# A change to a kernel

A Trainium2 kernel in Tile for eight cores. Each change is traced through the code before it is run; then its result is given, and at the end why.

## The inputs

From the reference program:

~~~python
D_MODEL = 1024
BATCH = 1
SEQ = 512
DEPTH = 2
N_BRANCH = 4
BRANCH_W = D_MODEL // 2
N_GROUPS = 4
GROUP_W = BRANCH_W // N_GROUPS
POOL_WINDOWS = (2, 4, 8, 16)
CONV_K = 31
SHORT_K = 3
CHUNK = 128
N_PIECES = 12
N_BRANCH_COLS = N_PIECES * BRANCH_W
IN_COLS = N_BRANCH_COLS + N_BRANCH * D_MODEL
RMS_EPS = 1e-6
LN_EPS = 1e-5
kernel_name = "hybrid_gated_parallel_mixers"
_first_inputs = setup_float32
_narrow_inputs = setup_float32
~~~

The reference program's inputs, by name, type and shape, before any split over the cores:

~~~text
x: bfloat16 [1, 512, 1024]
norm_g: bfloat16 [2, 1024]
w_in: bfloat16 [2, 1024, 10240]
pool_w: bfloat16 [2, 4, 128, 128]
pool_scale: bfloat16 [2, 512]
conv_w: bfloat16 [2, 31, 512]
conv_b: bfloat16 [2, 512]
conv_ln_g: bfloat16 [2, 512]
conv_ln_b: bfloat16 [2, 512]
sgu_ln_g: bfloat16 [2, 512]
sgu_ln_b: bfloat16 [2, 512]
sgu_w: bfloat16 [2, 4, 128, 128]
sgu_b: bfloat16 [2, 4, 128]
sc_w: bfloat16 [2, 3, 512]
w_branch: bfloat16 [2, 4, 512, 1024]
w_o: bfloat16 [2, 1024, 1024]
final_g: bfloat16 [1024]
~~~

## The kernel

This version passes the check below.

~~~python
import contextlib
import ml_dtypes
import numpy as np
import concourse.bass as bass
from concourse import mybir
BF = mybir.dt.bfloat16
F32 = mybir.dt.float32
I32 = mybir.dt.int32
ALU = mybir.AluOpType
ACTF = mybir.ActivationFunctionType
C8 = ("core_a", "core_b", "hbm")
G4 = ("core_a", "core_b")
GROUPS = [list(range(8))]
WINDOWS = (2, 4, 8, 16)
DEPTH, KT, H, NR, TJ = 2, 8, 256, 8, 32
RS = -0.3125
def input_shard_spec():
    return {
        "pool_w": (None, G4, None, "hbm"),
        "pool_scale": (None, C8),
        "conv_w": (None, None, C8),
        "conv_b": (None, C8),
        "conv_ln_g": (None, C8),
        "conv_ln_b": (None, C8),
        "sgu_ln_g": (None, C8),
        "sgu_ln_b": (None, C8),
        "sgu_w": (None, G4, None, None),
        "sgu_b": (None, G4, None),
        "sc_w": (None, None, C8),
    }
def pool_tables():
    s = np.arange(128)[:, None]
    t = np.arange(128)[None, :]
    out = np.zeros((4, 128, 384), np.float32)
    for g, win in enumerate(WINDOWS):
        d = t - s
        band = ((d >= 0) & (d < win)).astype(np.float32)
        eye = (d == 0).astype(np.float32)
        out[g, :, 0:128] = band / np.minimum(t + 1, win) - eye
        out[g, :, 128:256] = band / win - eye
        d2 = t + 128 - s
        out[g, :, 256:384] = ((d2 >= 0) & (d2 < win)).astype(np.float32) / win
    return out.astype(ml_dtypes.bfloat16)
def kernel(tc, ins, outs):
    nc = tc.nc
    V, S, P, PE, SY = nc.vector, nc.scalar, nc.gpsimd, nc.tensor, nc.sync
    dep = mybir.DependencyInfo(mybir.DependencyClass.Sync, mybir.DependencyReason.DATA)
    ptab = nc.inline_tensor(pool_tables(), name="pooltab")
    eye_np = np.concatenate([np.eye(128), np.tile(np.eye(64), (2, 1)), np.tile(np.eye(32), (4, 4)), np.triu(np.ones((128, 128)))], 1)
    etab = nc.inline_tensor(eye_np.astype(ml_dtypes.bfloat16), name="eyetab")
    with contextlib.ExitStack() as st:
        cst = st.enter_context(tc.sbuf_pool(name="cst", bufs=1))
        wp = st.enter_context(tc.sbuf_pool(name="wts", bufs=1))
        wk = st.enter_context(tc.sbuf_pool(name="wk", bufs=2))
        pp = st.enter_context(tc.psum_pool(name="pp", bufs=2))
        X = [cst.tile([128, 2, 1024], BF, name=f"X{hf}") for hf in range(2)]
        def xload(eng, hf, tt):
            eng.dma_start(out=X[hf][:, tt, :], in_=ins["x"][0, hf * H + tt * 128:hf * H + (tt + 1) * 128, :])
        for tt, eng in ((0, SY), (1, S)):
            for h in range(2):
                eng.dma_start(out=X[0][:, tt, h * 512:(h + 1) * 512], in_=ins["x"][0, tt * 128:(tt + 1) * 128, h * 512:(h + 1) * 512])
        eyes = cst.tile([128, 448], BF, name="eyes")
        S.dma_start(out=eyes[:, 0:192], in_=etab[:, 0:192])
        eye, eye2, tri = eyes[:, 0:128], eyes[:, 128:192], eyes[:, 320:448]
        pid = SY.partition_id()
        grp = pid // 2
        side = pid % 2
        warm = cst.tile([128, 1], F32, name="warm")
        V.memset(warm[:], 0.0)
        S.activation(warm[:], warm[:], ACTF.Sqrt)
        epsr = cst.tile([128, 1], F32, name="epsr")
        V.memset(epsr[:], RS * RS * 1e-6)
        ngr = cst.tile([16, 128], BF, name="ngr")
        S.dma_start(out=ngr[:], in_=ins["norm_g"].rearrange("l (e p) -> (l e) p", p=128))
        PS = cst.tile([20, DEPTH, 128], BF, name="PS")
        V.memset(PS[:], 0.0)
        P.dma_start(out=PS[16:17, :, 0:64], in_=ins["conv_ln_g"].rearrange("(o l) c -> o l c", o=1))
        P.dma_start(out=PS[16:17, :, 64:128], in_=ins["sgu_ln_g"].rearrange("(o l) c -> o l c", o=1))
        P.dma_start(out=PS[17:18, :, 0:64], in_=ins["conv_ln_b"].rearrange("(o l) c -> o l c", o=1))
        P.dma_start(out=PS[17:18, :, 64:128], in_=ins["pool_scale"].rearrange("(o l) c -> o l c", o=1))
        fgN = cst.tile([128, 256], BF, name="fgN")
        blk = cst.tile([128, 128], F32, name="blk")
        epsc = cst.tile([128, 1], F32, name="epsc")
        V.memset(epsc[:], 0.25e-6)
        wrm = cst.tile([128, 256], BF, name="wrm")
        V.memset(wrm[:], 0.0)
        one1 = cst.tile([1, 64], BF, name="one1")
        V.memset(one1[:], 1.0)
        wdma = []
        gate = []
        depth = [3]
        def wload(out, in_):
            i = SY.dma_start(out=out, in_=in_)
            while gate:
                tc.add_manual_dep(i.ins, gate.pop().name, dep, reason="behind this send")
            if len(wdma) >= depth[0]:
                tc.add_manual_dep(i.ins, wdma[-depth[0]].ins.name, dep, reason="pace")
            wdma.append(i)
        W = [{} for _ in range(DEPTH)]
        ptile = cst.tile([128, 384], BF, name="ptile")
        xo = cst.tile([128, 2, 256], BF, name="xo")
        def piece(l, i):
            return ins["w_in"][l, :, i * 512:(i + 1) * 512].rearrange("(k p) c -> p k c", p=128)[:, :, bass.ds(pid * 64, 64)]
        PAIRS = {1: (3, 10), 0: (2, 9), 2: (4, 7), 3: (11, 1), 4: (8, 5)}
        def load_T(l, T):
            W[l][T] = wp.tile([128, KT, 128], BF, name=f"w{l}_{T}")
            for hi in range(2):
                wload(W[l][T][:, :, hi * 64:(hi + 1) * 64], piece(l, PAIRS[T][hi]))
        def load_tm(l):
            W[l]["tm"] = wp.tile([128, KT, 192], BF, name=f"wtm{l}")
            wload(W[l]["tm"][:, :, 0:64], piece(l, 6))
            wload(W[l]["tm"][:, :, 64:192], ins["w_in"][l, :, 0:512].rearrange("(k p) c -> p k c", p=128)[:, :, bass.ds(grp * 128, 128)])
        def branch(q):
            return side * 2 + 1 if q == 0 else (1 - side) * 2
        def load_rest(l):
            w = W[l]
            w["g"] = [wp.tile([128, KT, 256], BF, name=f"wg{l}_{q}") for q in range(2)]
            w["b"] = wp.tile([128, NR, 256], BF, name=f"wb{l}")
            for q in range(2):
                for h in range(2):
                    wload(w["g"][q][:, h * 4:(h + 1) * 4, :],
                          ins["w_in"][l, h * 512:(h + 1) * 512, 6144:10240].rearrange("(k p) c -> p k c", p=128)
                          [:, :, bass.ds(branch(q) * 1024 + grp * 256, 256)])
            for q in range(2):
                wload(w["b"][q * 64:(q + 1) * 64, :, :],
                      ins["w_branch"][l].rearrange("n (r p) d -> p (n r) d", p=64)
                      [:, bass.ds(branch(q) * NR, NR), bass.ds(grp * 256, 256)])
        def load_o(l):
            w = W[l]
            w["o"] = wp.tile([128, KT, 1024], BF, name=f"wo{l}")
            for q in range(KT):
                wload(w["o"][:, q, :], ins["w_o"][l, q * 128:(q + 1) * 128, :])
            if l == 0:
                for g in range(4):
                    SY.dma_start(out=xo[g * TJ:(g + 1) * TJ, :, :],
                                 in_=ins["x"][0].rearrange("(h q) d -> q h d", h=2)[bass.ds(pid * TJ, TJ), :, g * 256:(g + 1) * 256])
        load_T(0, 1)
        SY.dma_start(out=PS[0:16, :, 0:64], in_=ins["conv_w"][:, 0:31:2, :].rearrange("l k c -> k l c"))
        SY.dma_start(out=PS[1:16, :, 64:128], in_=ins["conv_w"][:, 1:31:2, :].rearrange("l k c -> k l c"))
        for row, lo, k in ((18, 64, 0), (18, 0, 1), (19, 64, 2)):
            P.dma_start(out=PS[row:row + 1, :, lo:lo + 64], in_=ins["sc_w"][:, k:k + 1, :].rearrange("l k c -> k l c"))
        load_T(0, 0)
        load_T(0, 2)
        xload(SY, 1, 0)
        xload(SY, 1, 1)
        cbt = cst.tile([128, DEPTH, 64], BF, name="cbt")
        SY.dma_start(out=cbt[:], in_=ins["conv_b"].rearrange("(o l) c -> o l c", o=1).to_broadcast([128, DEPTH, 64]))
        load_T(0, 3)
        load_tm(0)
        SY.dma_start(out=ptile[:], in_=ptab[bass.ds(grp, 1), :, :].rearrange("o s t -> (o s) t"))
        load_T(0, 4)
        pwt = cst.tile([128, DEPTH, 64], BF, name="pwt")
        SY.dma_start(out=pwt[:], in_=ins["pool_w"][:, 0].rearrange("l c d -> c l d"))
        SY.dma_start(out=eyes[:, 192:448], in_=etab[:, 192:448])
        bbt = cst.tile([128, DEPTH, 64], BF, name="bbt")
        SY.dma_start(out=bbt[:], in_=ins["sgu_ln_b"].rearrange("(o l) c -> o l c", o=1).to_broadcast([128, DEPTH, 64]))
        wst = cst.tile([128, DEPTH, 128], BF, name="wst")
        SY.dma_start(out=wst[:], in_=ins["sgu_w"][:, 0].rearrange("l t s -> t l s"))
        sbt = cst.tile([1, DEPTH, 128], BF, name="sbt")
        SY.dma_start(out=sbt[:], in_=ins["sgu_b"].rearrange("l o t -> o l t"))
        fgB = cst.tile([128, 256], BF, name="fgB")
        for g in range(4):
            SY.dma_start(out=fgB[g * TJ:(g + 1) * TJ, :], in_=ins["final_g"][g * 256:(g + 1) * 256].rearrange("(o c) -> o c", o=1).to_broadcast([TJ, 256]))
        load_rest(0)
        load_o(0)
        def rsqrt(x, shape, tag, out):
            y0 = wk.tile(shape, F32, name=f"nr_y{tag}")
            a = wk.tile(shape, F32, name=f"nr_a{tag}")
            b = wk.tile(shape, F32, name=f"nr_b{tag}")
            q = wk.tile(shape, F32, name=f"nr_q{tag}")
            V.tensor_scalar(y0[:].bitcast(I32), x.bitcast(I32), -0.5, float(0x5F3759DF), ALU.mult, ALU.add)
            yield
            V.tensor_tensor(a[:], y0[:], y0[:], ALU.mult)
            yield
            V.tensor_tensor(b[:], a[:], x, ALU.mult)
            yield
            V.scalar_tensor_tensor(q[:], b[:], -4.2, b[:], ALU.add, ALU.mult)
            yield
            V.scalar_tensor_tensor(a[:], q[:], 7.0, b[:], ALU.add, ALU.mult)
            yield
            V.scalar_tensor_tensor(out, a[:], -7.0, y0[:], ALU.add, ALU.mult)
            yield
        dests, order = {}, []
        nosync = mybir.DependencyInfo(mybir.DependencyClass.NoSync, mybir.DependencyReason.DATA)
        def open_cc(key, dst):
            dests[key] = dst
        def send(key, src, **pat):
            dst = dests[key]
            with tc.collective(replica_groups=GROUPS, shared_outs=[dst], sems=1, stream=key[0]) as cc:
                inc = cc.remote_dma_broadcast_einops(dst, src, remote_sem=cc.sems[0], **pat)
                cc.wait_inc(cc.sems[0], inc, acquire=[dst])
            trig = cc.last_trigger.ins
            if order:
                tc.add_manual_dep(trig, order[-1].name, nosync, reason="send order")
            order.append(trig)
        def interleave(*gens):
            gens = list(gens)
            while gens:
                for g in list(gens):
                    try:
                        next(g)
                    except StopIteration:
                        gens.remove(g)
        def ahead(n, g):
            for _ in range(n):
                next(g)
            return g
        def run(gen):
            for _ in gen:
                pass
        HT = {}
        XR = [cst.tile([128, 256], F32, name=f"xr{hf}") for hf in range(2)]
        ngS = cst.tile([128, 16], F32, name="ngS")
        prm = [{} for _ in range(DEPTH)]
        def normT():
            pn = pp.tile([128, 16], BF, tag="tm", bufs=1, name="pn")
            PE.transpose(pn[:], ngr[:], eye[0:16, 0:16])
            V.tensor_scalar(ngS[:], pn[:], RS, None, ALU.mult)
        fn = {}
        def warm_up(n):
            pw = pp.tile([128, 512], F32, tag="bo", bufs=2, name="pw")
            for _ in range(n):
                PE.matmul(pw[:, 0:256], wrm[:, 0:128], wrm[:], start=True, stop=True)
        def first_sq(hf, tt):
            if tt == 0:
                fn[hf] = wk.tile([128, 2], F32, name="ms0")
            junk = wk.tile([128, 1024], BF, name="junk")
            S.activation(junk[:], X[hf][:, tt, :], ACTF.Square, scale=1.0 / 32.0, accum_out=fn[hf][:, tt:tt + 1])
        def first_norm(hf):
            fn[hf] = ms = wk.tile([128, 2], F32, name="ms0")
            for tt in range(2):
                ab = [wk.tile([128, 1], F32, name=f"ab{q}") for q in range(2)]
                ja = wk.tile([128, 512], BF, name="ja")
                S.activation(ja[:], X[hf][:, tt, 0:512], ACTF.Square, scale=1.0 / 32.0, accum_out=ab[0][:])
                jb = wk.tile([128, 512], BF, name="jb")
                half = X[hf][:, tt, 512:1024]
                V.scalar_tensor_tensor(jb[:], half, 1.0 / 1024.0, half, ALU.mult, ALU.mult, accum_out=ab[1][:])
                V.tensor_tensor(ms[:, tt:tt + 1], ab[0][:], ab[1][:], ALU.add)
        def first_scale(hf):
            ms = fn[hf]
            r0 = wk.tile([128, 2], F32, name="r0")
            dg = wk.tile([128, 2, 128], BF, name="dg")
            if hf == 0:
                sq = wk.tile([128, 2], F32, name="sq0")
                for tt in range(2):
                    S.activation(sq[:, tt:tt + 1], ms[:, tt:tt + 1], ACTF.Sqrt, scale=RS * RS, bias=epsr[:])
                    V.reciprocal(r0[:, tt:tt + 1], sq[:, tt:tt + 1])
                    V.tensor_scalar(dg[:, tt, :], eye, r0[:, tt:tt + 1], -1.0, ALU.mult, ALU.mult)
                S.activation(warm[:], warm[:], ACTF.Silu)
            else:
                me = wk.tile([128, 2], F32, name="me0")
                V.tensor_scalar(me[:], ms[:], 1e-6, None, ALU.add)
                run(rsqrt(me[:], [128, 2], "i", r0[:]))
                for tt in range(2):
                    V.tensor_scalar(dg[:, tt, :], eye, r0[:, tt:tt + 1], None, ALU.mult)
            fn[hf] = dg
        def first_T(hf):
            dg = fn[hf]
            HT[0, hf] = wk.tile([128, KT, NR, TJ], BF, name=f"hT{hf}")
            hv = HT[0, hf][:].rearrange("p e r j -> p e (r j)")
            pts = [pp.tile([128, 2, 256], F32, tag="bo" if q % 2 else "zz", bufs=2, name="pt") for q in range(4)]
            for tt in range(2):
                for q in range(4):
                    for e in range(2):
                        PE.matmul(pts[q][:, e, tt * 128:(tt + 1) * 128], X[hf][:, tt, (2 * q + e) * 128:(2 * q + e + 1) * 128], dg[:, tt, :],
                                  start=True, stop=True)
            for q in range(4):
                for e in range(2):
                    g = ngS[:, 2 * q + e:2 * q + e + 1]
                    if q % 2 == 0:
                        V.tensor_scalar(hv[:, 2 * q + e, :], pts[q][:, e, :], g, None, ALU.mult)
                    else:
                        S.activation(hv[:, 2 * q + e, :], pts[q][:, e, :], ACTF.Copy, scale=g)
        def derive_conv(l):
            d = prm[l]
            pv = pp.tile([128, 20], BF, tag="zz", bufs=2, name="pv")
            PE.transpose(pv[:], PS[:, l, :], eye[0:20, 0:20])
            d["vf"] = cst.tile([128, 3], F32, name=f"vf{l}")
            V.memset(d["vf"][0:64, 2:3], 1.0)
            V.tensor_copy(d["vf"][64:128, 2:3], pv[64:128, 17:18])
            V.tensor_scalar(d["vf"][:, 0:1], pv[:, 16:17], RS, None, ALU.mult)
            V.tensor_copy(d["vf"][:, 1:2], pv[:, 17:18])
            cw = cst.tile([128, 18], BF, name=f"cw{l}")
            V.tensor_scalar(cw[:, 0:16], pv[:, 0:16], 0.5, None, ALU.mult)
            V.tensor_copy(cw[:, 16:18], pv[:, 18:20])
            d["D"] = cst.tile([128, 18, 64], BF, name=f"D{l}")
            for eng, lo, hi in ((P, 0, 6), (V, 6, 18)) if l == 0 else ((V, 0, 18),):
                eng.tensor_tensor(d["D"][:, lo:hi, :], cw[:, lo:hi].unsqueeze(2).to_broadcast([128, hi - lo, 64]),
                                  eye2.unsqueeze(1).to_broadcast([128, hi - lo, 64]), ALU.mult)
            d["cb"] = cbt[:, l, :]
            d["pw"] = pwt[:, l, :]
        def derive_sgu(l):
            d = prm[l]
            pw_ = pp.tile([128, 128], BF, tag="zz", bufs=2, name="pw_")
            PE.transpose(pw_[:], wst[:, l, :], eye)
            d["wsT"] = cst.tile([128, 128], BF, name=f"wsT{l}")
            V.tensor_tensor(d["wsT"][:], pw_[:], tri, ALU.mult)
        def derive_R(l):
            d = prm[l]
            pr = pp.tile([128, 128], F32, tag="zz", bufs=2, name="pr")
            PE.matmul(pr[64:128, :], bbt[:, l, :], d["wsT"][:], start=True, stop=False)
            PE.matmul(pr[64:128, :], one1[:], sbt[:, l, :], start=False, stop=True)
            d["R"] = cst.tile([128, 128], F32, name=f"R{l}")
            V.tensor_copy(d["R"][64:128, :], pr[64:128, :])
        state = {}
        def proj(l, hf, out, wt):
            hT = HT[l, hf]
            for k in range(KT):
                PE.matmul(out.rearrange("p (r j) -> p r j", j=TJ), wt[:, k, :], hT[:, k, :, :], start=(k == 0), stop=(k == KT - 1))
        def T_tile(name):
            return pp.tile([128, 512], F32, tag="T", bufs=3, name=name)
        def zz(shape, name, dt=F32):
            return pp.tile(shape, dt, tag="zz", bufs=2, name=name)
        def open_a(l, hf):
            s = state[l, hf] = {}
            s["YV"] = wk.tile([128, 2, 2, 64], F32, name="YV")
            s["bs"] = wk.tile([128, 4, 6], F32, name="bs")
            s["bg"] = wk.tile([128, NR, 4, 6], F32, name=f"bg{hf}")
            open_cc(("c1", l, hf), s["bg"][:].rearrange("p r a b -> p r (a b)"))
            s["ZG"] = wk.tile([128, NR, H], BF, name="ZG")
            open_cc(("c2", l, hf), s["ZG"][:])
            s["ZS"] = wk.tile([128, 4, 2, H], BF, name="ZS")
        def open_b(l, hf):
            s = state[l, hf]
            s["MR"] = wk.tile([128, NR, 2, TJ], BF, name="MR")
            open_cc(("c4", l, hf), s["MR"][:])
            if l + 1 < DEPTH:
                HT[l + 1, hf] = wk.tile([128, KT, NR, TJ], BF, name=f"hT{hf}")
                open_cc(("c5", l, hf), HT[l + 1, hf][:])
            else:
                s["og"] = wk.tile([128, NR, 256], BF, name="og")
                for g in range(4):
                    open_cc((f"c6{g}", l, hf), s["og"][g * TJ:(g + 1) * TJ])
        def a1(l, hf, hook=None):
            a1_mm(l, hf, hook)
            a1_out(l, hf)
        def a1_mm(l, hf, hook=None):
            s, w = state[l, hf], W[l]
            if (l, hf) == (0, 0):
                p1 = s["p1"] = T_tile("p1")[:, 0:256]
            else:
                p1 = s["p1"] = pp.tile([128, 256], F32, tag="bo", bufs=2, name="p1")
            p01 = pp.tile([128, 512], F32, tag="tm", bufs=1, name="p01") if (l, hf) == (0, 1) else T_tile("p01")
            proj(l, hf, p1[:], w[1])
            if hook:
                hook()
            proj(l, hf, p01[:, 0:256], w[0])
            s["p01"] = p01
        def a1_out(l, hf):
            s = state[l, hf]
            p01 = s["p01"]
            sg = wk.tile([128, H], BF, name="sg")
            S.activation(sg[0:64, :], s["p1"][0:64, :], ACTF.Tanh, scale=0.5)
            S.activation(sg[64:128, :], s["p1"][64:128, :], ACTF.Copy)
            Y = s["Y"] = wk.tile([128, 288], BF, name=f"Y{hf}")
            CX = s["CX"] = wk.tile([128, H + 2], BF, name=f"CX{hf}")
            if hf == 0:
                V.memset(Y[0:64, 0:30], 0.0)
                V.memset(CX[64:128, 0:2], 0.0)
            else:
                V.tensor_copy(Y[0:64, 0:30], state[l, 0]["Y"][0:64, 256:286])
                V.tensor_copy(CX[64:128, 0:2], state[l, 0]["CX"][64:128, 256:258])
            V.memset(Y[64:128, 0:1], 0.0)
            V.scalar_tensor_tensor(Y[0:64, 30:286], sg[0:64, :], 1.0, p01[0:64, 0:256], ALU.add, ALU.mult)
            V.tensor_tensor(CX[64:128, 2:258], sg[64:128, :], p01[64:128, 0:256], ALU.mult)
            V.tensor_copy(Y[64:128, 1:287], Y[0:64, 0:286])
            V.tensor_copy(CX[0:64, 0:H], CX[64:128, 1:H + 1])
        def a_tm(l, hf):
            s, w = state[l, hf], W[l]
            hT = HT[l, hf]
            ptm = pp.tile([128, 2, 192], F32, tag="tm", bufs=1, name="ptm")
            for tt in range(2):
                for k in range(KT):
                    PE.matmul(ptm[:, tt, :], hT[:, k, 4 * tt:4 * tt + 4, :], w["tm"][:, k, :], start=(k == 0), stop=(k == KT - 1))
            YV, bs = s["YV"], s["bs"]
            S.activation(YV[:, :, 1, :], ptm[:, :, 0:64], ACTF.Copy)
            px = s["px"] = wk.tile([128, 2, 128], BF, name=f"px{hf}")
            S.activation(px[:], ptm[:, :, 64:192], ACTF.Copy)
            for i in (1, 3):
                V.bn_stats(bs[:, i, :], YV[:, i // 2, i % 2, :])
        def a_conv(l, hf):
            s, d = state[l, hf], prm[l]
            Y, YV, bs = s["Y"], s["YV"], s["bs"]
            pcv = pp.tile([128, 2, 64], F32, tag="bo", bufs=2, name="pcv")
            for tt in range(2):
                for j in range(16):
                    PE.matmul(pcv[:, tt, :], Y[:, 2 * j + tt * 128:2 * j + tt * 128 + 128], d["D"][:, j, :], start=(j == 0), stop=(j == 15))
            V.tensor_tensor(YV[:, :, 0, :], pcv[:], d["cb"].unsqueeze(1).to_broadcast([128, 2, 64]), ALU.add)
            for i in (0, 2):
                V.bn_stats(bs[:, i, :], YV[:, i // 2, i % 2, :])
        def a_c1(l, hf):
            send(("c1", l, hf), state[l, hf]["bs"][:].rearrange("p a b -> p (a b)"), repeat="R p f -> S p R f")
        def a_T2(l, hf):
            s, w = state[l, hf], W[l]
            s["p23"] = T_tile("p23")
            proj(l, hf, s["p23"][:, 0:256], w[2])
        def a_T3(l, hf):
            s, w = state[l, hf], W[l]
            proj(l, hf, s["p23"][:, 256:512], w[3])
            gt = s["gt"] = wk.tile([128, 512], BF, name="gt")
            S.activation(gt[:], s["p23"][:], ACTF.Silu)
        def a_pool(l, hf):
            s, px = state[l, hf], state[l, hf]["px"]
            ppl = zz([128, H], "ppl")
            for tt in range(2):
                first = hf == 0 and tt == 0
                o = ppl[:, tt * 128:(tt + 1) * 128]
                PE.matmul(o, px[:, tt, :], ptile[:, 0:128] if first else ptile[:, 128:256], start=True, stop=first)
                if not first:
                    prev = px[:, 0, :] if tt else state[l, 0]["px"][:, 1, :]
                    PE.matmul(o[:, 0:16], prev, ptile[:, 256:272], start=False, stop=True)
            pl = s["pl"] = wk.tile([128, H], BF, name="pl")
            S.activation(pl[:], ppl[:], ACTF.Copy)
        def a_T4(l, hf, hook=None):
            s, w, d = state[l, hf], W[l], prm[l]
            CX = s["CX"]
            s["p4"] = T_tile("p4")
            proj(l, hf, s["p4"][:, 0:256], w[4])
            if hook:
                hook()
            a_pool(l, hf)
            pz1 = s["pz1"] = zz([128, H], "pz1")
            PE.matmul(pz1[0:64, :], d["D"][:, 16, :], CX[:, 0:H], start=True, stop=False)
            PE.matmul(pz1[0:64, :], d["D"][64:128, 17, :], CX[64:128, 2:2 + H], start=False, stop=True)
            PE.matmul(pz1[64:128, :], d["pw"], s["pl"][:], start=True, stop=True)
        def g_ug(l, hf):
            s = state[l, hf]
            gt, p4 = s["gt"], s["p4"]
            V.tensor_tensor(gt[0:64, 256:512], gt[0:64, 256:512], p4[0:64, 0:256], ALU.mult)
            yield
            V.tensor_tensor(gt[64:128, 0:256], gt[64:128, 0:256], p4[64:128, 0:256], ALU.mult)
            yield
        def g_Z1(l, hf):
            s, d = state[l, hf], prm[l]
            Z1 = s["Z1"] = wk.tile([128, H], BF, name="Z1")
            V.scalar_tensor_tensor(Z1[:], s["pz1"][:], d["vf"][:, 2:3], s["gt"][:, 256:512], ALU.mult, ALU.mult)
            yield
        def z1_copy(l, hf):
            s = state[l, hf]
            S.activation(s["ZS"][:, :, 1, :], s["Z1"][:].unsqueeze(1).to_broadcast([128, 4, H]), ACTF.Copy)
        def a_gate(l, hf, i, h):
            s, w = state[l, hf], W[l]
            if i == 0 and h == 0:
                s["tg"] = wk.tile([128, 2, 512], BF, name="tg")
            if h == 0:
                s["pg"] = T_tile("pg")
            proj(l, hf, s["pg"][:, h * 256:(h + 1) * 256], w["g"][h][:, :, (1 - i) * 128:(2 - i) * 128])
            if h == 1:
                S.activation(s["tg"][:, i, :], s["pg"][:], ACTF.Tanh, scale=0.5)
        def g_ln(l, hf):
            s = state[l, hf]
            bg, YV = s["bg"], s["YV"]
            mv = wk.tile([128, 4, 2], F32, name="mv")
            for i in range(4):
                V.bn_aggr(mv[:, i, :], bg[:, :, i, :])
            yield
            ve = wk.tile([128, 4], F32, name="ve")
            V.tensor_scalar(ve[:], mv[:, :, 1], 1e-5, None, ALU.add)
            yield
            rs = wk.tile([128, 4], F32, name="rsl")
            yield from rsqrt(ve[:], [128, 4], "l", rs[:])
            s["yv"] = wk.tile([128, 2, 2, 64], BF, name="yv")
            nb = wk.tile([128, 4], F32, name="nb")
            V.scalar_tensor_tensor(nb[:], mv[:, :, 0], -1.0, rs[:], ALU.mult, ALU.mult)
            s["ln"] = mv, rs, nb
            yield
        def ln_out(l, hf):
            s = state[l, hf]
            YV = s["YV"]
            mv, rs, nb = s["ln"]
            yv = s["yv"]
            for i in (0, 2):
                S.activation(yv[:, i // 2, i % 2, :], YV[:, i // 2, i % 2, :], ACTF.Identity, scale=rs[:, i:i + 1], bias=nb[:, i:i + 1])
            for i in (1, 3):
                V.tensor_scalar(yv[:, i // 2, i % 2, :], YV[:, i // 2, i % 2, :], mv[:, i, 0:1], rs[:, i:i + 1], ALU.subtract, ALU.mult)
        def a_z0(l, hf):
            s, d = state[l, hf], prm[l]
            yv = s["yv"]
            pz0 = zz([128, H], "pz0")
            for tt in range(2):
                PE.matmul(pz0[64:128, tt * 128:(tt + 1) * 128], yv[:, tt, 1, :], d["wsT"][:], start=True, stop=True)
                PE.matmul(pz0[0:64, tt * 128:(tt + 1) * 128], yv[:, tt, 0, :], eye, start=True, stop=True)
            cs = s["cs"] = wk.tile([128, H], BF, name="cs")
            s["pz0"] = pz0
            S.activation(cs[0:64, :], pz0[0:64, :], ACTF.Silu, scale=d["vf"][0:64, 0:1], bias=d["vf"][0:64, 1:2])
        def z0_out(l, hf):
            z0_dve(l, hf)
            z0_send(l, hf)
        def z0_dve(l, hf):
            s, d = state[l, hf], prm[l]
            gt, cs, pz0 = s["gt"], s["cs"], s["pz0"]
            Z0 = wk.tile([128, H], BF, name="Z0")
            V.scalar_tensor_tensor(cs[64:128, :].rearrange("p (a t) -> p a t", a=2), pz0[64:128, :].rearrange("p (a t) -> p a t", a=2),
                                   d["vf"][64:128, 0:1], d["R"][64:128, :].unsqueeze(1).to_broadcast([64, 2, 128]), ALU.mult, ALU.add)
            V.tensor_tensor(Z0[:], cs[:], gt[:, 0:256], ALU.mult)
            s["Z0"] = Z0
        def z0_send(l, hf):
            s = state[l, hf]
            Z0 = s["Z0"]
            V.tensor_copy(s["ZS"][:, :, 0, :], Z0[:].unsqueeze(1).to_broadcast([128, 4, H]))
            send(("c2", l, hf), s["ZS"][:].rearrange("p c s f -> p (c s) f"), rearrange="R p S f -> S p R f")
        def b_last_mm():
            s, w = state[1, 1], W[1]
            zg = s["ZG"]
            s["bl"] = []
            for t in range(2):
                ps = [zz([128, 128], "bl") if t == 0 else T_tile("bl") for _ in range(2)]
                s["bl"].append(ps)
                for r in range(NR):
                    for q in range(2):
                        rows = slice(q * 64, (q + 1) * 64)
                        PE.matmul(ps[q][:, 0:128], w["b"][rows, r, 0:128], zg[rows, r, t * 128:(t + 1) * 128], start=(r == 0), stop=(r == NR - 1))
        def b_last_merge():
            s = state[1, 1]
            for t in range(2):
                m = [wk.tile([128, 128], BF, name=f"ml{q}") for q in range(2)]
                for q in range(2):
                    V.scalar_tensor_tensor(m[q][:], s["tg"][:, 1, q * H + t * 128:q * H + (t + 1) * 128], 1.0, s["bl"][t][q][:, 0:128], ALU.add, ALU.mult)
                V.tensor_tensor(s["mg"][:, 4 * t:4 * t + 4, 0, :], m[0][:].rearrange("p (s j) -> p s j", j=TJ),
                                m[1][:].rearrange("p (s j) -> p s j", j=TJ), ALU.add)
            send(("c4", 1, 1), s["mg"][:], rearrange="R p S t j -> S p R t j")
        def b_res():
            s = state[1, 1]
            s["xh"] = wk.tile([128, 256], BF, name="xh")
            s["xl"] = wk.tile([128, 256], BF, name="xl")
            V.tensor_scalar(s["xh"][:], XR[1][:], 2.0, None, ALU.mult)
            V.scalar_tensor_tensor(s["xl"][:], XR[1][:], 2.0, s["xh"][:], ALU.mult, ALU.subtract)
        def b_res_mm():
            s = state[1, 1]
            s["pl_"] = T_tile("pxl")
            for n, q in enumerate(("xh", "xl")):
                PE.matmul(s["pl_"][:, 0:256], eye, s[q][:], start=(n == 0), stop=False)
        def b_last_o():
            s, w = state[1, 1], W[1]
            MS, px_ = s["MS"], s["pl_"]
            for r in range(NR):
                for g in range(4):
                    PE.matmul(px_[g * TJ:(g + 1) * TJ, 0:256], MS[:, r // 2, r % 2, :], w["o"][:, r, g * 256:(g + 1) * 256], start=False, stop=(r == NR - 1),
                              tile_position=(0, g * TJ))
            sj = wk.tile([128, 256], BF, name="sj")
            ssq = s["ssq"] = wk.tile([128, 1], F32, name="ssq")
            S.activation(sj[:], px_[:, 0:256], ACTF.Square, scale=1.0 / 64.0, accum_out=ssq[:])
            b_sq(1, 1)
            sd = wk.tile([128, 1], F32, name="sd")
            S.activation(sd[:], s["psq"][:], ACTF.Sqrt, scale=4.0 * RS * RS)
            s["rr"] = wk.tile([128, 1], F32, name="rr")
            V.reciprocal(s["rr"][:], sd[:])
        def b_mm(l, hf, z):
            s, w = state[l, hf], W[l]
            if z:
                ps = [pp.tile([128, H], F32, tag="bo", bufs=2, name="bo") for _ in range(2)]
            else:
                ps = [zz([128, H], "bo") for _ in range(2)]
            s["bo", z] = ps
            zg = s["ZG"]
            for r in range(NR):
                for q in range(2):
                    rows = slice(q * 64, (q + 1) * 64)
                    PE.matmul(ps[q][:], w["b"][rows, r, z * 128:(z + 1) * 128], zg[rows, r, :], start=(r == 0), stop=(r == NR - 1))
        def g_merge(l, hf, z):
            s = state[l, hf]
            if z:
                s["mg"] = wk.tile([128, NR, 2, TJ], BF, name="mg")
            m = [wk.tile([128, H], BF, name=f"m{z}{q}") for q in range(2)]
            for q in range(2):
                V.scalar_tensor_tensor(m[q][:], s["tg"][:, 1 - z, q * H:(q + 1) * H], 1.0, s["bo", z][q][:], ALU.add, ALU.mult)
                yield
            V.tensor_tensor(s["mg"][:, :, z, :], m[0][:].rearrange("p (s j) -> p s j", j=TJ), m[1][:].rearrange("p (s j) -> p s j", j=TJ), ALU.add)
            yield
            if not z:
                send(("c4", l, hf), s["mg"][:], rearrange="R p S t j -> S p R t j")
        def b_merge(l, hf, z):
            run(g_merge(l, hf, z))
        def b_ms(l, hf):
            s = state[l, hf]
            MR = s["MR"]
            MS = s["MS"] = wk.tile([128, 4, 2, TJ], BF, name="MS")
            mv_ = MR[:].rearrange("p (c s) t j -> p c s (t j)", s=2)
            V.tensor_tensor(MS[:].rearrange("p c t j -> p c (t j)"), mv_[:, :, 0, :], mv_[:, :, 1, :], ALU.add)
        def b_o(l, hf):
            s, w = state[l, hf], W[l]
            MS = s["MS"]
            px_ = zz([128, 256], "px_")
            for r in range(NR):
                for g in range(4):
                    PE.matmul(px_[g * TJ:(g + 1) * TJ, :], MS[:, r // 2, r % 2, :], w["o"][:, r, g * 256:(g + 1) * 256], start=(r == 0), stop=(r == NR - 1),
                              tile_position=(0, g * TJ))
            V.scalar_tensor_tensor(XR[hf][:], px_[:], 0.5, XR[hf][:] if l else xo[:, hf, :], ALU.mult, ALU.add)
            sj = wk.tile([128, 256], BF, name="sj")
            ssq = s["ssq"] = wk.tile([128, 1], F32, name="ssq")
            S.activation(sj[:], XR[hf][:], ACTF.Square, scale=1.0 / 32.0, accum_out=ssq[:])
        def b_sq(l, hf):
            s = state[l, hf]
            psq = s["psq"] = pp.tile([128, 1], F32, tag="tm", bufs=1, name="psq")
            PE.matmul(psq[:], blk[:], epsc[:], start=True, stop=False)
            PE.matmul(psq[:], blk[:], s["ssq"][:], start=False, stop=True)
        def g_rms(l, hf):
            s = state[l, hf]
            rr = s["rr"] = wk.tile([128, 1], F32, name="rr")
            yield from rsqrt(s["psq"][:], [128, 1], "r", rr[:])
            if l + 1 < DEPTH:
                hs = s["hs"] = wk.tile([128, 256], BF, name="hs")
                V.tensor_scalar(hs[:], XR[hf][:], rr[:], None, ALU.mult)
                yield
        def b_hT(l, hf):
            s = state[l, hf]
            pth = pp.tile([128, 2, 128], BF, tag="bo", bufs=2, name="pth")
            for h in range(2):
                PE.transpose(pth[:, h, :], s["hs"][:, h * 128:(h + 1) * 128], eye)
            hsd = wk.tile([128, KT, TJ], BF, name="hsd")
            nrm = ngS[:, (l + 1) * 8:(l + 2) * 8].rearrange("p (g h) -> p h g", h=2).unsqueeze(3).to_broadcast([128, 2, 4, TJ])
            V.tensor_tensor(hsd[:].rearrange("p (g h) j -> p h g j", h=2), pth[:].rearrange("p h (g j) -> p h g j", j=TJ), nrm, ALU.mult)
            send(("c5", l, hf), hsd[:], repeat="R p e j -> S p e R j")
        def fin_out(l, hf):
            s = state[l, hf]
            ot = wk.tile([128, 256], BF, name="ot")
            V.scalar_tensor_tensor(ot[:], s["pl_"][:, 0:256] if hf else XR[hf][:], s["rr"][:], (fgN if hf else fgB)[:], ALU.mult, ALU.mult)
            og = s["og"]
            for g in range(4):
                rows = slice(g * TJ, (g + 1) * TJ)
                send((f"c6{g}", l, hf), ot[rows, :], repeat="R p f -> S p R f")
                (SY if hf == 0 else (SY, S)[g % 2]).dma_start(
                    out=outs[0][0, hf * H:(hf + 1) * H, g * 256:(g + 1) * 256].rearrange("(r p) c -> p r c", p=TJ),
                    in_=og[rows])
        EN = mybir.EngineType
        with tc.manual_schedule(engines={EN.PE, EN.DVE, EN.Activation}):
            c00, c01, c10, c11 = (0, 0), (0, 1), (1, 0), (1, 1)
            first_norm(0)
            first_scale(0)
            warm_up(27)
            normT()
            first_T(0)
            open_a(*c00)
            a1(*c00, lambda: (derive_conv(0), first_sq(1, 0)))
            first_sq(1, 1)
            a_T2(*c00)
            first_scale(1)
            a_conv(*c00)
            a_T3(*c00)
            first_T(1)
            a_tm(*c00)
            a_c1(*c00)
            a_T4(*c00)
            run(g_ug(*c00))
            derive_sgu(0)
            run(g_Z1(*c00))
            z1_copy(*c00)
            run(g_ln(*c00))
            ln_out(*c00)
            open_a(*c01)
            a1_mm(*c01)
            a_T2(*c01)
            derive_R(0)
            a_z0(*c00)
            a_gate(*c00, 0, 0)
            z0_out(*c00)
            a1_out(*c01)
            a_gate(*c00, 0, 1)
            derive_conv(1)
            a_gate(*c00, 1, 0)
            derive_sgu(1)
            a_gate(*c00, 1, 1)
            V.tensor_scalar(fgN[:], fgB[:], -RS, None, ALU.mult)
            V.tensor_scalar(fgB[:], fgB[:], RS, None, ALU.mult)
            V.tensor_copy(blk[:], eyes[:, 192:320])
            open_b(*c00)
            b_mm(*c00, 1)
            b_merge(*c00, 1)
            b_mm(*c00, 0)
            b_merge(*c00, 0)
            gate.append(order[-1])
            load_T(1, 1)
            load_T(1, 0)
            a_conv(*c01)
            a_tm(*c01)
            a_c1(*c01)
            a_T3(*c01)
            b_ms(*c00)
            b_o(*c00)
            a_T4(*c01, lambda: b_sq(*c00))
            interleave(ahead(3, g_ln(*c01)), g_rms(*c00))
            ln_out(*c01)
            a_gate(*c01, 0, 0)
            b_hT(*c00)
            gate.append(order[-1])
            load_tm(1)
            run(g_ug(*c01))
            run(g_Z1(*c01))
            a_z0(*c01)
            z1_copy(*c01)
            z0_out(*c01)
            gate.append(order[-1])
            load_T(1, 2)
            load_T(1, 3)
            load_T(1, 4)
            load_rest(1)
            a_gate(*c01, 0, 1)
            a_gate(*c01, 1, 0)
            a_gate(*c01, 1, 1)
            derive_R(1)
            open_a(*c10)
            open_b(*c01)
            a1(*c10)
            b_mm(*c01, 1)
            b_merge(*c01, 1)
            b_mm(*c01, 0)
            b_merge(*c01, 0)
            a_conv(*c10)
            a_tm(*c10)
            a_c1(*c10)
            a_T2(*c10)
            b_ms(*c01)
            b_o(*c01)
            a_T3(*c10)
            b_sq(*c01)
            a_T4(*c10)
            interleave(ahead(3, g_ln(*c10)), g_rms(*c01))
            ln_out(*c10)
            run(g_ug(*c10))
            a_gate(*c10, 0, 0)
            run(g_Z1(*c10))
            b_hT(*c01)
            a_z0(*c10)
            z1_copy(*c10)
            z0_out(*c10)
            gate.append(order[-1])
            load_o(1)
            a_gate(*c10, 0, 1)
            a_gate(*c10, 1, 0)
            a_gate(*c10, 1, 1)
            open_a(*c11)
            open_b(*c10)
            a1(*c11)
            a_T2(*c11)
            a_conv(*c11)
            a_tm(*c11)
            a_c1(*c11)
            a_T3(*c11)
            b_mm(*c10, 1)
            b_merge(*c10, 1)
            b_mm(*c10, 0)
            b_merge(*c10, 0)
            run(g_ln(*c11))
            ln_out(*c11)
            a_T4(*c11)
            run(g_ug(*c11))
            a_z0(*c11)
            run(g_Z1(*c11))
            z1_copy(*c11)
            z0_out(*c11)
            a_gate(*c11, 0, 0)
            b_ms(*c10)
            a_gate(*c11, 0, 1)
            b_o(*c10)
            a_gate(*c11, 1, 0)
            b_sq(*c10)
            run(g_rms(*c10))
            fin_out(*c10)
            b_res()
            open_b(*c11)
            b_mm(*c11, 1)
            b_merge(*c11, 1)
            a_gate(*c11, 1, 1)
            S.activation(warm[:], warm[:], ACTF.Sqrt)
            b_res_mm()
            b_last_mm()
            b_last_merge()
            warm_up(14)
            b_ms(*c11)
            b_last_o()
            fin_out(*c11)
~~~

## The check

Each version is built for the chip and then run in the instruction-level simulator with its race detector on. The run must end, and the outputs must be finite and agree with the reference within bounds. A version can fail by a data race, a semaphore race, a deadlock, NaN or inf, wrong values, a read of memory that it has not written, or a refusal by the build. The simulator fills memory that was never written with NaN and refuses most reads of bytes that still belong to an earlier tile. Tile gives a tile its slot at its first write; tiles of one tag take their slots in the order in which the code first writes them, while other ready work may be reordered; a deadlock over slots is found when the kernel is built.

## Change 1, to the kernel above

~~~diff
--- before.py
+++ after.py
@@ -201,6 +201,9 @@
                         next(g)
                     except StopIteration:
                         gens.remove(g)
+        def chain(*gens):
+            for g in gens:
+                yield from g
         def ahead(n, g):
             for _ in range(n):
                 next(g)
@@ -627,7 +630,7 @@
             c00, c01, c10, c11 = (0, 0), (0, 1), (1, 0), (1, 1)
             first_norm(0)
             first_scale(0)
-            warm_up(27)
+            warm_up(23)
             normT()
             first_T(0)
             open_a(*c00)
@@ -737,18 +740,16 @@
             a_c1(*c11)
             a_T3(*c11)
             b_mm(*c10, 1)
-            b_merge(*c10, 1)
             b_mm(*c10, 0)
-            b_merge(*c10, 0)
-            run(g_ln(*c11))
+            a_T4(*c11)
+            interleave(chain(g_merge(*c10, 1), g_merge(*c10, 0)), g_ln(*c11))
             ln_out(*c11)
-            a_T4(*c11)
             run(g_ug(*c11))
+            a_gate(*c11, 0, 0)
+            run(g_Z1(*c11))
             a_z0(*c11)
-            run(g_Z1(*c11))
             z1_copy(*c11)
             z0_out(*c11)
-            a_gate(*c11, 0, 0)
             b_ms(*c10)
             a_gate(*c11, 0, 1)
             b_o(*c10)
~~~

### Trace

1. The hunks, in order.
- `chain` is a new Python generator helper; no buffer is touched.
- `warm_up(27)` becomes `warm_up(23)`: four fewer matmuls into `pw` (tag "bo").
- In the c11 block both `b_mm(*c10, ...)` calls now come before any merge. `a_T4(*c11)` moves ahead of the merges, which run as generators interleaved with `g_ln(*c11)`. This touches tags "bo", "zz" and "T", plus `mg`, `mv` and `rsl`.
- `a_gate(*c11, 0, 0)` moves up to follow `g_ug`, and `g_Z1` moves before `a_z0`. This touches tags "T" and "zz".

2. Warm-up. `pw` is written with `start=True, stop=True` from `wrm`, which `V.memset(wrm[:], 0.0)` fills. No instruction reads `pw`, so the count 23 reaches no value.

3. Does the chained merge create names before they are used? `g_merge(c10, 1)` runs `s["mg"] = wk.tile(...)` at its first step, and `g_merge(c10, 0)` starts only after the first generator ends. Chain steps 1 to 3 yield after two multiplies and the z=1 add; steps 4 to 6 do the same for z=0. The seventh resume executes `send(("c4", l, hf), ...)`. `g_ln` has 1+1+6+1 = 9 yields, so the send is traced inside it, after both halves of `mg` are written. Names `m00`, `m01`, `m10` and `m11` stay separate.

4. PSUM slots. Tags hold zz 2, bo 2, T 3 and tm 1, eight banks in all. `b_mm(c10,1)` takes both bo slots; the earlier `p1` and `pcv` of c11 were consumed by `a1_out` and `a_conv`. `b_mm(c10,0)` then takes both zz slots; the earlier c10 `pz0` and c01 `px_` have had their last reads. Next `a_T4` asks for `p4` (T: the readers of `p01`, `p23` and `pg` are already issued) and for `ppl` in zz, which is full.

5. Can the wait for `ppl` close a cycle? PE stops at the first `ppl` matmul until the z=0, q=0 tile is released. Its only reader is `V.scalar_tensor_tensor(m[q][:], ..., s["bo", z][q][:], ...)` on VectorE, later in the code but on another queue. VectorE must first issue the z=1 multiplies, the early `g_ln` steps and the z=1 add. The multiplies need the c10 `b_mm` results, already ahead on PE, and `tg` of c10, written by ScalarE much earlier. None needs `ppl`, `pl` or `pz1`. ScalarE's next entry is the `pl` copy, waiting for PE; nothing VectorE needs before the merges stands behind it.

6. Does `g_ln` inside that chain add a dependence? `bn_aggr` of `bg` waits for c1 of c11 from all cores. `a_c1(*c11)` precedes both `b_mm` calls on every core, and sends `bs`, filled by `a_conv` and `a_tm`. The c1 trigger also precedes c4 in `order`. A core stopped at `ppl` has therefore already supplied its c1 inputs. Hence the z=0, q=0 multiply runs and `ppl` gets that bank; q=1 frees the other for `pz1`, which also needs `pl` from ScalarE. The line is acyclic: b_mm, merges, ppl, pl, pz1.

7. After the merges, `ln_out(c11)` on ScalarE waits for `rs` and `nb` from VectorE, all issued before. `g_ug` reads `p4` and `gt`. `a_gate(c11,0,0)` takes a T slot for `pg`; `tg` is first written only at h == 1 in `a_gate(c11,0,1)`, still after c01's and c10's uses were issued. `pg` and `p4` with one spare fit three slots. `b_o`, `b_sq` and the remaining gates keep their order.

8. `g_Z1` before `a_z0`: `Z1` needs `pz1`, `vf` and `gt`, all written. `pz0` then takes the zz slot of `ppl`, whose reader is the `pl` copy. `z1_copy` and `z0_out` still follow `Z1` and `cs`, so both `ZS` halves precede the c2 send.

9. Send order: c1(c11), c4(c10), c2(c11), as before. `b_ms(c10)` still follows the c4 send and reads `MR` opened by `open_b(*c10)`. SBUF tiles `mv`, `ve` and `rsl` keep two slots, and the c01 readers are earlier.

10. Bank sharing: `ppl` reuses a bank after its VectorE reader; slot release depends on all accessors. The first `ppl` matmul has `start=True`, and the Trainium skill's PSUM page says this clears the written-bits over the bank and overwrites, so old sums do not leak.

11. Weighing: no fault follows. The riskiest new access is the `ppl` write with zz full, closed by the z=0 `V.scalar_tensor_tensor` on a queue that waits for nothing behind `ppl`. How the builder's manual schedule treats a release traced later is not printed; that is the residual risk, and it would show as a build deadlock. The forecast is a pass.

Verdict before the run: it passes the check (chance of passing: 86 in 100).

### Result

The version passed the check.

## Why change 1 passed

A near version deadlocked:

~~~text
concourse.bass_interp.DeadlockException: Deadlock detected!
Tile ppl_1474 (needed by I-1475, InstMatmult from kernel.py::411) is waiting for a slot of tag 'zz' of pool 'pp' (bufs=2); all of that tag's slots are held by bo_1447, bo_1448.
If the tiles on a line above must be live at the same time, raise bufs= for their tag or give some of them another tag.
Core 0, ins I-1476, InstMatmult from kernel.py::414 deadlocked waiting for instruction I-1475, InstMatmult from kernel.py::411 to start in instruction I-1476
Core 0, ins I-1477, InstMatmult from kernel.py::411 deadlocked waiting for instruction I-1476, InstMatmult from kernel.py::414 to start in instruction I-1477
[cut]
~~~

From that version to this one:

~~~diff
--- before.py
+++ after.py
@@ -743,5 +743,5 @@
             b_mm(*c10, 0)
             a_T4(*c11)
-            interleave(ahead(2, g_merge(*c10, 1)), g_ln(*c11))
+            interleave(chain(g_merge(*c10, 1), g_merge(*c10, 0)), g_ln(*c11))
             ln_out(*c11)
             run(g_ug(*c11))
@@ -751,5 +751,4 @@
             z1_copy(*c11)
             z0_out(*c11)
-            b_merge(*c10, 0)
             b_ms(*c10)
             a_gate(*c11, 0, 1)
~~~

The riskiest place is tag "zz", with two buffers. `b_mm(*c10, 0)` fills both with `bo` tiles, and `a_T4(*c11)` then needs `ppl` there before PE can go on. Each `bo` slot returns only after its `V.scalar_tensor_tensor(m[q][:], ...)` in `g_merge(c10, 0)`.

`interleave(chain(g_merge(*c10, 1), g_merge(*c10, 0)), g_ln(*c11))` puts those reads on VectorE ahead of everything that needs `ppl`. Before the first of them come two z=1 multiplies, the z=1 add and the first three `g_ln` steps. These wait for PE results issued before `ppl` and for the c1 statistics, whose send precedes both `b_mm` calls.

The near version ran only z=1 there and left `b_merge(*c10, 0)` after `z0_out(*c11)`. VectorE then met `g_Z1` first, which reads `pz1`; PE writes `pz1` only after `ppl`, and `ppl` waited for the reads behind `g_Z1`. The message names that state: `ppl_1474` waits for a 'zz' slot, all held by `bo_1447, bo_1448`. The VectorE half of the cycle comes from the code. The rule, two slots for tag 'zz' freed only after the readers, comes from the message and the code.

On a chip. No chip run of this version is shown, and a pass in the simulator leaves that open.

The trace in hindsight. The forecast was right. Step 5 decided it, tracing `ppl` to the z=0 multiplies and finding nothing ahead of them that needs `ppl`; step 6 closed the `g_ln` wait across cores.

Step 4 is false in "the earlier c10 `pz0` and c01 `px_`": after `px_` came c10's `ppl`, `pz1` and `pz0`, so the last two zz holders are c10's `pz1` and `pz0`. Both were read, in `g_Z1` and `z0_dve`, before `b_mm(*c10, 0)`, so the conclusion stands.

The result settles step 11's doubt: the builder accepted this release, traced after the waiting tile, where the reader is on another queue and does not wait for that tile.

To carry over. When matmuls or merges are reordered so that one tag's slots are all full, find the reader that frees each slot and check that nothing ahead of it on its own in-order queue needs the tile waiting for that slot.
